# A change to a kernel

A Trainium2 kernel in raw Bass. Each change is traced through the code before it is run; then its result is given, and at the end why.

## The inputs

From the reference program:

~~~python
D_MODEL = 2048
BATCH = 1
SEQ = 256
DEPTH = 1
MEM_LEN = 256
MEM_HEADS = 4
MEM_HEAD_DIM = D_MODEL // MEM_HEADS
BLOCK_Q = 128
SB_HEADS = 8
SB_HEAD_DIM = D_MODEL // 16
SB_WIDTH = SB_HEADS * SB_HEAD_DIM
DIFF_HEADS = 8
DIFF_V_DIM = D_MODEL // 16
DIFF_QK_DIM = DIFF_V_DIM // 2
DIFF_Q_WIDTH = DIFF_HEADS * 2 * DIFF_QK_DIM
DIFF_WIDTH = DIFF_HEADS * DIFF_V_DIM
MIX_WIDTH = SB_WIDTH + DIFF_WIDTH
IN_SPLITS = (SB_WIDTH, SB_WIDTH, SB_WIDTH, DIFF_Q_WIDTH, DIFF_Q_WIDTH, DIFF_WIDTH)
IN_WIDTH = sum(IN_SPLITS)
ROPE_DIM = DIFF_QK_DIM // 4
ROPE_THETA = 500000.0
PEER_HEADS = 8
N_KEYS = 128
N_EXPERTS = N_KEYS * N_KEYS
PEER_TOPK = 16
PEER_QUERY_DIM = 256
PEER_HALF = PEER_QUERY_DIM // 2
PEER_TOKEN_BLOCK = 128
LN_EPS = 1e-5
RMS_EPS = 1e-6
DEEPNORM_ALPHA = (2 * DEPTH) ** 0.25
DEEPNORM_BETA = (8 * DEPTH) ** -0.25
kernel_name = "hybrid_stickbreak_diffattn_peer_deepnorm"
_drawn_inputs = setup_inputs
def setup_inputs(seed: int = 0) -> dict:
    key = jax.random.key(seed)
    ks = jax.random.split(key, 24)
    f32 = jnp.float32
    beta = DEEPNORM_BETA
    nrm = lambda k, shape: jax.random.normal(k, shape, dtype=f32)
    col_scale = jnp.concatenate([jnp.ones((2 * SB_WIDTH,), f32), beta * jnp.ones((SB_WIDTH,), f32),
                                 jnp.ones((2 * DIFF_Q_WIDTH,), f32), beta * jnp.ones((DIFF_WIDTH,), f32)])
    mkv_scale = jnp.concatenate([jnp.ones((D_MODEL,), f32), beta * jnp.ones((D_MODEL,), f32)])
    return {
        "x": nrm(ks[0], (BATCH, SEQ, D_MODEL)),
        "mem": nrm(ks[1], (BATCH, MEM_LEN, D_MODEL)),
        "w_in": nrm(ks[2], (DEPTH, D_MODEL, IN_WIDTH)) * (D_MODEL ** -0.5) * col_scale,
        "sb_norm_gain": 1.0 + 0.02 * nrm(ks[3], (DEPTH, SB_HEADS, SB_HEAD_DIM)),
        "df_lambda": 0.1 * nrm(ks[4], (DEPTH, 4, DIFF_QK_DIM)),
        "df_subln_gain": 1.0 + 0.02 * nrm(ks[5], (DEPTH, DIFF_V_DIM)),
        "w_o": nrm(ks[6], (DEPTH, MIX_WIDTH, D_MODEL)) * (MIX_WIDTH ** -0.5) * beta,
        "ln1_gain": 1.0 + 0.02 * nrm(ks[7], (DEPTH, D_MODEL)),
        "ln1_bias": 0.02 * nrm(ks[8], (DEPTH, D_MODEL)),
        "w_mq": nrm(ks[9], (DEPTH, D_MODEL, D_MODEL)) * (D_MODEL ** -0.5),
        "w_mkv": nrm(ks[10], (DEPTH, D_MODEL, 2 * D_MODEL)) * (D_MODEL ** -0.5) * mkv_scale,
        "w_mo": nrm(ks[11], (DEPTH, D_MODEL, D_MODEL)) * (D_MODEL ** -0.5) * beta,
        "ln2_gain": 1.0 + 0.02 * nrm(ks[12], (DEPTH, D_MODEL)),
        "ln2_bias": 0.02 * nrm(ks[13], (DEPTH, D_MODEL)),
        "w_pq": nrm(ks[14], (DEPTH, D_MODEL, PEER_HEADS * PEER_QUERY_DIM)) * (D_MODEL ** -0.5),
        "peer_sub_keys": nrm(ks[15], (DEPTH, 2, N_KEYS, PEER_HALF)) * (PEER_HALF ** -0.5),
        "peer_u": nrm(ks[16], (DEPTH, N_EXPERTS, D_MODEL)) * (D_MODEL ** -0.5),
        "peer_v": nrm(ks[17], (DEPTH, N_EXPERTS, D_MODEL)) * beta,
        "ln3_gain": 1.0 + 0.02 * nrm(ks[18], (DEPTH, D_MODEL)),
        "ln3_bias": 0.02 * nrm(ks[19], (DEPTH, D_MODEL)),
    }
def setup_inputs(seed=0):
    import zlib
    import numpy as np
    out = dict(_drawn_inputs(seed))
    spreads = {}
    factors = {'df_lambda': 3.234,
     'ln3_gain': 23.036,
     'ln3_bias': 23.541,
     'df_subln_gain': 2.676,
     'sb_norm_gain': 2.927}
    for name, (base, spread) in spreads.items():
        noise = np.random.default_rng([zlib.crc32(name.encode()), seed]).standard_normal(out[name].shape)
        drawn = base * np.exp(spread * noise) if base else spread * noise
        out[name] = __import__('jax').numpy.asarray(drawn.astype(out[name].dtype))
    for name, factor in factors.items():
        out[name] = (out[name] * factor).astype(out[name].dtype)
    return out
~~~

## The kernel

This version passes the check below. Parts that the changes do not touch are left out, as marked.

~~~python
import math
from collections import namedtuple
from contextlib import ExitStack
import concourse.bass as bass
from concourse import mybir
F32 = mybir.dt.float32
F32R = mybir.dt.float32r
U32 = mybir.dt.uint32
ALU = mybir.AluOpType
ACT = mybir.ActivationFunctionType
AX_X = mybir.AxisListType.X
P = 128
BANK = 512
# ... lines 14 to 19 left out
class Steps:
    def __init__(self, eng, sem):
        self.eng, self.sem, self.base, self.n = eng, sem, 0, 0
# ... lines 23 to 25 left out
    def wait(self, but=0):
        self.eng.wait_ge(self.sem, self.base + self.n - but)
    def enter(self, i, per):
        self.start, self.per = self.base + self.n, per
        self.base, self.n = self.start + i * per, 0
    def leave(self, times):
        assert self.n == self.per, (self.n, self.per)
        self.base, self.n = self.start + times * self.per, 0
def layer_program(nc, x, mem, w_in, sb_gain, df_lambda, df_gain, w_o, ln1_g, ln1_b, w_mq, w_mkv,
                  w_mo, ln2_g, ln2_b, w_pq, sub_keys, peer_u, peer_v, ln3_g, ln3_b, rope, out):
    D = x.shape[2]
    NT = x.shape[1] // P
    T = NT * P
    KB = D // P
    SK = 2
    NS = KB // SK
    NP = D // BANK
    SBH, DH = sb_gain.shape[1], sb_gain.shape[2]
# ... lines 44 to 47 left out
    NKEY = sub_keys.shape[2]
# ... lines 49 to 51 left out
    SB_SCALE, DF_SCALE, M_SCALE = DH ** -0.5, QD ** -0.5, (D // MH) ** -0.5
    assert (P, T, KB, NP) == (DH, 2 * P, 16, 4) and NKEY == P and PH == SBH == 8
    x_rows = x[0].rearrange("(t p) n -> p t n", p=P)
    mem_rows = mem[0].rearrange("(t p) n -> p t n", p=P)
# ... lines 56 to 61 stand in the diff
        def sb(name, cols, dt=F32):
            return ctx.enter_context(nc.sbuf_tensor(name, [P, cols], dt))
        def sem(name):
            return ctx.enter_context(nc.semaphore(name))
        RC = NT * D
        RAW, SPLIT = 8, 4
        SC = SK * BANK
        base = -(-nc.sbuf_base // 32) * 32
        TEMPS = 5632
        MASKS = 3 * P + T
        arena = sb("arena", 7 * RC + (RAW + 2 * SPLIT) * SC + TEMPS + MASKS + SBW)
# ... lines 73 to 80 stand in the diff
        ring = at("weight_ring", 0, RING)
        ta = at("temps", TA, TEMPS)
        ta_parts = at("temp_parts", TA, TEMPS, F32R)
        masks = at("masks", TA + TEMPS, MASKS)
        sbg = at("sb_gains", TA + TEMPS + MASKS, SBW)
        mask_parts = at("mask_parts", TA + TEMPS, MASKS, F32R)
        sbg_parts = at("sb_gain_parts", TA + TEMPS + MASKS, SBW, F32R)
        before, neg_after, neg_ones = [masks[:, n * P:(n + 1) * P] for n in range(3)]
# ... lines 89 to 92 left out
        def rows(r):
            return r[:, :].rearrange("p (t n) -> p t n", t=NT)
        def parts(hi, lo):
            return [[r[:, k * T:(k + 1) * T] for k in range(KB)] for r in (hi, lo)]
        def mixed_rest(k):
            kind, b, hh = k // SBH, k % SBH // 2, k % 2
# ... lines 99 to 110 left out
        x_in, mkT, x2 = rows(r5), blocks(r5), rows(r5)
        mem_in, mv, key_scores = rows(r6), rows(r6), rows(r6)
        def slots(r, n, first=0):
            return [r[:, (first + s) * SC:(first + s + 1) * SC] for s in range(n)]
        raw, w_hi, w_lo = slots(ring, RAW), slots(split_ring, SPLIT), slots(split_ring, SPLIT, SPLIT)
        UW = KB // 2 * P
        US = 3
# ... lines 118 to 132 stand in the diff
        v_hi, v_lo = [[parts_at] + [r5_parts[:, 2 * HALF + n * QTR:2 * HALF + (n + 1) * QTR]] +
                      [p3[:, (4 + 2 * s + n) * QTR:(5 + 2 * s + n) * QTR] for s in range(2)]
                      for n, parts_at in enumerate((mask_parts[:, 0:QTR], sbg_parts[:, SBW - QTR:SBW]))]
# ... lines 136 to 148 stand in the diff
        keysT = sb("keysT", 2 * NKEY)
        iota = sb("iota", TOPK)
        small = sb("small", 128)
# ... lines 152 to 157 stand in the diff
        k_st = ta[:, 0:512]
        df_st = ta[:, 512:1536].rearrange("p (t q c) -> p t q c", t=NT, q=2)
        ZC = 3 * P
        e_z = [ta[:, 1536 + n * ZC:1536 + (n + 1) * ZC] for n in range(2)]
        sp_z = [ta[:, 2304 + n * ZC:2304 + (n + 1) * ZC] for n in range(2)]
        sb_n = ta[:, 1536:2048].rearrange("p (b c) -> p b c", b=4)
# ... lines 164 to 195 left out
        ps = ctx.enter_context(nc.psum_tensor("ps", [P, 8, BANK], F32))
        def bank(b, n=1):
            return ps[:, b:b + n, :].rearrange("p b c -> p (b c)")
        x_landed = [sem(f"x_landed{q}") for q in range(NP)]
# ... lines 200 to 217 left out
        z_landed, gb_landed = sem("z_landed"), sem("gb_landed")
# ... lines 219 to 223 left out
        ks_ready, ks_copied = sem("ks_ready"), sem("ks_copied")
        spilled, x2_landed = sem("spilled"), sem("x2_landed")
        zeros_set, zeroed, g_added = sem("zeros_set"), sem("zeroed"), sem("g_added")
        sc_ready, top_ready, ntop_ready, gexp_ready = sem("sc_ready"), sem("top_ready"), sem("ntop_ready"), sem("gexp_ready")
        gsum_ready, gate_ready, idx_ready = sem("gsum_ready"), sem("gate_ready"), sem("idx_ready")
        u_landed = [sem(f"u_landed{s}") for s in range(US)]
        u_turned, u_hi_ready, u_lo_ready, u_used = sem("u_turned"), sem("u_hi_ready"), sem("u_lo_ready"), sem("u_used")
        gelu_ready = sem("gelu_ready")
        g_landed, e_scaled = [sem(f"g_landed{s}") for s in range(2)], sem("e_scaled")
# ... lines 233 to 238 stand in the diff
        IN_PAIRS = w_in.shape[2] // (2 * BANK)
        MKV0 = IN_PAIRS
        WO0 = MKV0 + w_mkv.shape[2] // (2 * BANK)
        MQ0 = WO0 + NP // 2
        MO0 = MQ0 + NP // 2
        PQ0 = MO0 + NP // 2
# ... lines 245 to 250 left out
        def _(sp):
            def load_x(qs):
                for q in qs:
                    cols = slice(q * BANK, (q + 1) * BANK)
                    sp.dma_start(x_in[:, :, cols], x_rows[:, :, cols]).then_inc(x_landed[q], 16)
            def load_pair(w, i, pair, first=False):
                for j in range(PS):
                    if not (first and j < RAW):
                        sp.wait_ge(lo_ready, pair * PS + (j + 1 - RAW))
                    cols = w[0][:, bass.ds(i * 2 * BANK + (j // NS) * BANK, BANK)]
                    src = cols.rearrange("(s k p) n -> s p k n", s=NS, p=P)[j % NS]
                    dst = raw[j % RAW].rearrange("p (k n) -> p k n", k=SK)
                    sp.dma_start(dst, src).then_inc(w_landed[j % RAW], 16)
# ... lines 264 to 267 left out
            sp.dma_start(mem_in, mem_rows).then_inc(mem_landed, 16)
# ... lines 269 to 273 left out
            def load_query_weights(pair, js):
                rows_of = w_pq[0].rearrange("(m q k s) n -> m q s k n", m=2, q=4, k=KB // 2)
                for j in js:
                    sp.wait_ge(lo_ready, (PQ0 + pair) * PS + (j + 1 - RAW))
                    m, k = j % NS // 4, SK * (j % 4)
                    cols = slice((2 * pair + j // NS) * BANK, (2 * pair + j // NS + 1) * BANK)
                    for q in range(4):
                        dst = raw[j % RAW][32 * q:32 * q + 32, :].rearrange("p (k n) -> p k n", k=SK)
                        sp.dma_start(dst, rows_of[m][q][:, k:k + SK, cols]).then_inc(w_landed[j % RAW], 16)
# ... lines 283 to 288 stand in the diff
                src = peer_u[0][bass.ds(i * P, P), h * (D // 2):(h + 1) * (D // 2)]
                src = src.rearrange("(c r) (q x) -> q r c x", c=4, q=4)
# ... lines 291 to 297 stand in the diff
            for u in range(US, 8):
                sp.wait_ge(u_turned, u - US + 1)
                load_u(u // 2, u % 2, u % US)
            with sp.Fori(0, (UNITS - 8) // 6 - 0) as n:
                for k in range(6):
                    u = 8 + k
                    sp.wait_ge(u_turned, n * 6 + (u - US + 1))
                    load_u(n * 3 + u // 2, u % 2, u % US)
            for u in range(8 + (UNITS - 8) // 6 * 6, UNITS):
# ... lines 307 to 313 stand in the diff
                        sp.wait_ge(u_turned, UNITS - n)
                    elif first:
                        sp.wait_ge(u_used, UNITS)
                    else:
                        sp.wait_ge(v_lo_ready, i * 4 + (2 * n + 2 - 8))
                    sp.dma_start(v_raw[2 * b + n], peer_v[0][bass.ds(i * NKEY, NKEY), n * HALF:(n + 1) * HALF])\
                        .then_inc(v_landed[2 * b + n], 16)
            sp.wait_ge(g_added, NT * PH * TOPK * 16)
# ... lines 322 to 325 left out
            with sp.Fori(1, NKEY // 2) as i:
                for b in range(2):
                    sp.wait_ge(e_scaled, i * 2 + (b - 1))
                    load_gates(i * 2 + b, b)
                    load_v(i * 2 + b, b)
            for n in range(2 * NT):
                t, cols = n // 2, slice(n % 2 * D // 2, (n % 2 + 1) * D // 2)
                sp.wait_ge(y_ready, n + 1)
                sp.dma_start(out_rows[:, t, cols], y_out[:, t, cols]).then_inc(y_stored, 16)
            sp.wait_ge(y_stored, 16 * 2 * NT)
        @block.tensor
        def _(pe):
# ... lines 338 to 345 left out
            def slices(kind, js, pair, acts, par, spare):
                b0 = 2 * par
                for j in js:
# ... lines 349 to 352 left out
                    for k in range(SK):
                        kk = j % NS * SK + k
                        a_hi, a_lo = acts[0][kk], acts[1][kk]
                        first, last = kk == 0, kk == KB - 1
# ... lines 357 to 362 left out
                        else:
                            for nb in range(4):
                                for n, (a, w) in enumerate(((a_hi, hi), (a_lo, hi), (a_hi, lo))):
                                    m = nc.tensor.matmul(ps[:, b0 + nb // 2, (nb % 2) * T:(nb % 2 + 1) * T],
# ... lines 367 to 369 left out
                                                         skip_group_check=True)
# ... lines 371 to 397 left out
            def attention_body(b, kind):
# ... lines 399 to 427 left out
                for hh in range(2):
                    pe.wait_ge(sp_ready, b * 2 + hh + 1)
                    nc.tensor.matmul(ps[:, 2 + hh, 0:ZC], neg_after[:, :], sp_z[hh], start=True, stop=False,
                                     skip_group_check=True)
                    nc.tensor.matmul(ps[:, 2 + hh, P:T], neg_ones[:, :], sp_z[hh][:, T:ZC], start=False, stop=True,
                                     skip_group_check=True).then_inc(stick_ready, 1)
# ... lines 434 to 522 left out
            def key_products(pair, s):
# ... lines 524 to 529 left out
                m.then_inc(ks_ready, 1)
# ... lines 531 to 534 left out
                slices("cols", range(10, 16), pair, x2T, 1, 1)
                key_products(pair, 1)
            def native_unit(i, h, slot, b):
# ... lines 538 to 567 stand in the diff
                    m = nc.tensor.matmul(ps[:, 4 * t + q, :], e[:, c], v, start=first and n == 0, stop=False,
                                         skip_group_check=True)
                return m
            def last_block(i, b):
                pe.wait_ge(e_lo_ready, i + 1)
# ... lines 573 to 576 left out
                        m = products(t, q, b)
                    m.then_inc(v_used, 2)
            def mix_block(i, b, first=False):
# ... lines 580 to 585 stand in the diff
                    for t in range(NT):
                        m = products(t, q, b, first)
                    m.then_inc(v_used, 1)
            pe.wait_ge(gelu_ready, NKEY - 1 + HELD)
            for b in range(2):
                mix_block(b, b, first=b == 0)
            with pe.Fori(1, NKEY // 2 - 1) as i:
# ... lines 593 to 598 stand in the diff
            steps = Steps(act, act_step)
            act.dma_start(rope_cs[:, :].rearrange("p (t c) -> p t c", t=NT),
                          rope.rearrange("(t p) c -> p t c", p=P)).then_inc(small_landed, 16)
            act.dma_start(lam_in, df_lambda[0].rearrange("a d -> (a d)").partition_broadcast(P)).then_inc(small_landed, 16)
            act.dma_start(sbg[:, :], sb_gain[0].rearrange("h d -> (h d)").partition_broadcast(P)).then_inc(small_landed, 16)
            act.dma_start(dfg[:, :], df_gain[0].partition_broadcast(P)).then_inc(small_landed, 16)
            act.sem_inc(proj_taken, CREDIT)
            act.sem_inc(ks_copied, CREDIT)
            act.sem_inc(oT_copied, CREDIT)
            act.sem_inc(gelu_ready, HELD)
            act.sem_inc(pT_copied, CREDIT)
            def copy_turned(dst, nth, groups):
                for g in groups:
                    act.wait_ge(turned, nth + g + 1)
                    nc.scalar.activation(dst[:, g * 2 * T:(g + 1) * 2 * T], ps[:, 4 + (nth + g) % 4, :],
                                         ACT.Copy).then_inc(turned_hi, 1)
# ... lines 615 to 623 left out
            def split_hi(pair, js, start=False):
                for j in js:
# ... lines 626 to 632 left out
                    nc.scalar.activation(w_hi[j % SPLIT], raw[j % RAW], ACT.Copy).then_inc(hi_ready, 1)
            def take(kind, dst, col, pair, s, b0):
                act.wait_ge(w_used, pair * PS + (s + 1) * NS)
                if kind == "rows":
                    nc.scalar.activation(dst[:, :, bass.ds(col, BANK)], ps[:, b0:b0 + 2, :],
                                         ACT.Copy).then_inc(proj_taken, 1)
                else:
                    nc.scalar.activation(dst[:, bass.ds(col, 2 * BANK)], bank(b0, 2), ACT.Copy).then_inc(proj_taken, 1)
# ... lines 641 to 659 left out
            def attention_body(b, kind):
# ... lines 661 to 685 left out
                dst, width = (r5, 2 * BANK) if kind == "cols" else (mv, BANK)
# ... lines 687 to 740 left out
            nc.scalar.activation(keysT[:, :], ps[:, 7, 0:2 * NKEY], ACT.Copy).then_inc(keysT_copied, 1)
            copy_turned_whole(p1, 24, [xw[:, g * 2 * T:(g + 1) * 2 * T] for g in range(8)])
            def copy_scores(n, tk, panels=NP):
                act.wait_ge(ks_copied, panels + CREDIT)
                nc.scalar.activation(tk.sc, r6[:, bass.ds(n * 2 * NKEY, 2 * NKEY)], ACT.Copy).then_inc(sc_ready, 1)
            def gate_exps(n, tk):
                act.wait_ge(top_ready, n + 1)
                nc.scalar.activation(tk.ntop, tk.top[:, 0:1], ACT.Copy, scale=-1.0).then_inc(ntop_ready, 1)
                act.wait_ge(ntop_ready, n + 1)
                nc.scalar.activation(tk.top, tk.top, ACT.Exp, bias=tk.ntop, accum_out=tk.gsum).then_inc(gexp_ready, 1)
            def gate_shares(n, tk):
                act.wait_ge(gexp_ready, n + 1)
                act.wait_ge(gsum_ready, n + 1)
                nc.scalar.activation(gate_all[:, bass.ds(n * TOPK, TOPK)], tk.top, ACT.Copy, scale=tk.gsum).then_inc(gate_ready, 1)
            for i in range(NP // 2):
                def take_scores(s):
                    act.wait_ge(ks_ready, i * 2 + s + 1)
                    nc.scalar.activation(key_scores[:, :, bass.ds((i * 2 + s) * BANK, BANK)],
                                         ps[:, 4 + 2 * s:6 + 2 * s, :], ACT.Copy).then_inc(ks_copied, 1)
                def take_queries(s):
# ... lines 761 to 763 left out
                    nc.scalar.activation(pq_st[s].rearrange("p b t -> p (b t)"), bank(2 * s, 2),
                                         ACT.Copy).then_inc(proj_taken, 1)
# ... lines 766 to 780 left out
                else:
# ... lines 782 to 786 left out
                    split_hi(PQ0 + i, range(12, 16))
                    gate_shares(1, tk_first)
                    take_queries(1)
# ... lines 790 to 816 stand in the diff
                gate_shares(n, tk)
            act.preload_act_table_set("gelu_and_others")
            with act.Fori(0, SPREAD - MOVED) as m:
                spread_search(m, tk_first)
            with act.Fori(SPREAD - MOVED, SPREAD) as m:
                spread_search(m, tk_last)
            act.preload_act_table_set("gelu_and_others")
            done = NATIVE + SPREAD * PER
            with act.Fori(0, (UNITS - 4 - done) // 6) as n:
                for b in range(3):
                    for h in range(2):
                        unit_hi(n * 6 + (done + 3 + 2 * b + h), (2 * b + h) % US)
                    take_hidden(n * 3 + (done // 2 + b), b)
            unit_hi(UNITS - 1, (UNITS - 1) % US)
            take_hidden(NKEY - 2, (NKEY - 2) % 3)
            def expert_parts(i, b, first=False):
# ... lines 833 to 839 stand in the diff
                if not first:
                    act.wait_ge(v_used, i * 4 + (q - 3))
                nc.scalar.activation(v_hi[q], v_raw[2 * b + q // 2][:, q % 2 * QTR:(q % 2 + 1) * QTR],
                                     ACT.Copy).then_inc(v_hi_ready, 1)
            def v_parts(pair, b, last=False):
                i = pair * 2 + b
                for q in range(4):
                    v_part(i, pair, b, q)
                    if q == 1 and not last:
                        expert_parts(i + 1, 1 - b)
            act.wait_ge(u_turned, UNITS)
            v_part(0, 0, 0, 0, first=True)
            act.wait_ge(u_used, UNITS - 1)
            expert_parts(0, 0, True)
            v_part(0, 0, 0, 1, first=True)
            take_hidden(NKEY - 1, (NKEY - 1) % 3)
            expert_parts(1, 1, True)
# ... lines 857 to 863 stand in the diff
            v_parts(NKEY // 2 - 1, 1, last=True)
        @block.gpsimd
        def _(pool):
            steps = Steps(pool, pool_step)
            pool.sem_inc(o_normed, CREDIT)
            for dst, v in ((ident, 0.0), (before, 1.0), (neg_after, -1.0), (neg_ones, -1.0), (causal, 0.0)):
# ... lines 870 to 885 left out
            pool.sem_inc(consts_ready, 1)
# ... lines 887 to 894 left out
            def power(src, dst, nth):
                pool.wait_ge(ms_ready, nth)
                nc.gpsimd.tensor_tensor(dst, src, nhalf, ALU.pow).then_inc(rms_ready, 1)
# ... lines 898 to 902 left out
            def stage(b):
                nc.gpsimd.tensor_copy(k_st, r1[:, bass.ds(b * 2 * T + SBH * T, 2 * T)]).then_inc(k_staged, 1)
                src = df_qk.rearrange("p t (q c) -> p t q c", q=2)[:, :, :, bass.ds(b * 2 * P, 2 * P)]
# ... lines 906 to 920 left out
            for n, (g, b) in enumerate(((ln1_g, ln1_b), (ln2_g, ln2_b))):
                if n:
                    pool.wait_ge(x_ready, 4 * n)
                pool.dma_start(gain_b, g[0].partition_broadcast(P)).then_inc(gb_landed, 16)
                if n == 0:
                    pool.dma_start(bias_b, b[0].partition_broadcast(P)).then_inc(gb_landed, 16)
                else:
                    for c in range(8):
                        src = b[0].rearrange("(c k s) -> c k s", c=8, s=32)[c]
                        pool.dma_start(by_mixed(bias_b)[:, c // 4, :, c % 4], src.partition_broadcast(P)).then_inc(gb_landed, 16)
                pool.wait_ge(var_ready, n + 1)
                nc.gpsimd.tensor_tensor(rstd, veps, nhalf[:, 0:NT], ALU.pow).then_inc(rstd_ready, 1)
                for g in range(8):
# ... lines 934 to 936 left out
                    src = xw[:, g * 2 * T:(g + 1) * 2 * T] if n else whole[g % 4]
                    nc.gpsimd.tensor_tensor(lo, src, hi.bitcast(F32), ALU.subtract).then_inc(turned_lo_ready, 1)
                if n == 0:
                    pool.wait_ge(cT_ready, MH)
                    pool.dma_start(keys_in.rearrange("p (s d) -> p s d", s=2),
# ... lines 942 to 947 stand in the diff
                if n:
                    pool.wait_ge(g_added, n * TOPK * 16)
                carry_wait()
# ... lines 951 to 963 stand in the diff
                nc.gpsimd.tensor_tensor(rstd[:, t:t + 1], veps[:, t:t + 1], nhalf[:, 0:1], ALU.pow).then_inc(rstd_ready, 1)
        @block.vector
        def _(dve):
# ... lines 967 to 970 left out
            def turned_lo(dst, nth, groups):
                for g in groups:
                    hi, lo = [r[:, g * 2 * T:(g + 1) * 2 * T] for r in dst]
                    dve.wait_ge(turned_hi, nth + g + 1)
                    nc.vector.tensor_tensor(lo, ps[:, 4 + (nth + g) % 4, :], hi.bitcast(F32),
                                            ALU.subtract).then_inc(turned_taken, 1)
            def split_lo(pair, js):
                for j in js:
                    dve.wait_ge(hi_ready, pair * PS + j + 1)
                    nc.vector.tensor_tensor(w_lo[j % SPLIT], raw[j % RAW], w_hi[j % SPLIT].bitcast(F32),
                                            ALU.subtract).then_inc(lo_ready, 1)
# ... lines 982 to 991 left out
            dve.sem_inc(roped, 1)
# ... lines 993 to 1106 left out
            def norm(z, dst, nth):
# ... lines 1108 to 1112 left out
                dve.wait_ge(gb_landed, (32, 32 + 16 + 128)[nth])
                for q in range(NP):
# ... lines 1115 to 1126 left out
                    for t in range(NT):
                        steps.wait(but=NT - 1 - t)
                        now, bias = dst[:, t, cols], bias_b[:, cols]
                        if nth:
                            now, bias = [by_mixed(a)[:, q // 2, :, 2 * (q % 2):2 * (q % 2) + 2] for a in (dst[:, t], bias_b)]
# ... lines 1132 to 1139 left out
            for h in range(MH):
# ... lines 1141 to 1143 left out
                nc.vector.tensor_scalar(nmx[:, 2 * h:2 * h + 2], mx[:, 2 * h:2 * h + 2], -M_SCALE, None,
                                        ALU.mult).then_inc(cmax_ready, 1)
# ... lines 1146 to 1152 left out
            for g in range(KB // 2):
                hi, lo = [r[:, g * 2 * T:(g + 1) * 2 * T] for r in (p1, p3)]
                dve.wait_ge(co_hi, g + 1)
                nc.vector.tensor_tensor(lo, ps[:, 4 + g % 4, :], hi.bitcast(F32), ALU.subtract).then_inc(co_copied, 1)
            residual(x1, x1, MO0)
            norm(x1, x2, 1)
            def turn_unit(u, slot, nth, held=True):
                dve.wait_ge(u_landed[slot], nth * 64)
                if held:
# ... lines 1162 to 1169 stand in the diff
                both = [slice(s * NKEY, (s + 1) * NKEY) for s in range(2)]
                first = [slice(16 * s, 16 * s + 8) for s in range(2)]
                second = [slice(16 * s + 8, 16 * s + 16) for s in range(2)]
# ... lines 1173 to 1222 left out
                nc.vector.tensor_scalar(idx_all[:, bass.ds(n * TOPK, TOPK)], tk.idxf, float(T), token[:, bass.ds(n, 1)],
                                        ALU.mult, ALU.add).then_inc(idx_ready, 1)
            GROUPS = 13
# ... lines 1226 to 1231 left out
                dve.wait_ge(sc_ready, n + 1)
                search(n, tk_first, rest_between)
                split_lo(PQ0, [20 + 8 * n])
# ... lines 1235 to 1287 stand in the diff
                    nc.vector.tensor_tensor(v_lo[q], v_raw[2 * b + q // 2][:, q % 2 * QTR:(q % 2 + 1) * QTR],
                                            v_hi[q].bitcast(F32), ALU.subtract).then_inc(v_lo_ready, 1)
                    if q == 0 and not last:
                        scale(i + 1, 1 - b)
# ... lines 1292 to 1302 stand in the diff
                    dve.wait_ge(x2_landed, 256)
                chunk = [slice(q * BANK, (q + 1) * BANK) for q in range(NP)]
                for q in range(NP + 1):
                    if q < NP:
                        steps.did(nc.vector.scalar_tensor_tensor(out=y_out[:, t, chunk[q]], in0=x2_back[:, t, chunk[q]], scalar=ALPHA,
                                                                 in1=ps[:, 4 * t + q, :], op0=ALU.mult, op1=ALU.add))
                    if q > 0:
                        steps.wait(but=int(q < NP))
# ... lines 1311 to 1313 left out
                nc.vector.tensor_scalar(veps[:, t:t + 1], mvar[:, t, 1:2], LN_EPS, None, ALU.add).then_inc(var_ready, 1)
                dve.wait_ge(gb_landed, 208)
# ... lines 1316 to 1320 left out
                for n, c in enumerate(halves_of):
                    steps.wait(but=1 - n)
                    nc.vector.scalar_tensor_tensor(out=y_out[:, t, c], in0=y_out[:, t, c], scalar=rstd[:, t:t + 1],
                                                   in1=bias3_b[:, c], op0=ALU.mult, op1=ALU.add).then_inc(y_ready, 1)
# ... lines 1325 to 1347 left out
~~~

## The check

Each version is built for the chip and then run in the instruction-level simulator with its race detector on. The run must end, and the outputs must be finite and agree with the reference within bounds. A version can fail by a data race, a semaphore race, a deadlock, NaN or inf, wrong values, a read of memory that it has not written, or a refusal by the build. The simulator fills memory that was never written with NaN and refuses most reads of bytes that still belong to an earlier tile.

## Change 1, to the kernel above

~~~diff
--- before.py
+++ after.py
@@ -56,6 +56,7 @@
     out_rows = out[0].rearrange("(t p) n -> p t n", p=P)
     gates_dram = nc.dram_tensor("gates_scratch", (P * P * T,), F32, kind="Internal").ap()
     x2_dram = nc.dram_tensor("x2_scratch", (P, NT * D), F32, kind="Internal").ap()
+    picked_dram = nc.dram_tensor("x2_picked_scratch", (32, D), F32, kind="Internal").ap()
     gates_by_one = gates_dram.rearrange("(e one) -> e one", one=1)
     gates_by_expert = gates_dram.rearrange("(e t) -> e t", t=T)
     with ExitStack() as ctx:
@@ -73,8 +74,7 @@
         def at(name, col, cols, dt=F32):
             return nc.alloc_sbuf_tensor_at(name, [P, cols], dt, offset=base + 4 * col)
         RING = (RAW + 2 * SPLIT) * SC
-        HOME = {0: RING, 2: RING + RC, 4: RING + 2 * RC, 6: RING + 3 * RC, 1: RING + 4 * RC, 3: RING + 5 * RC,
-                5: RING + 6 * RC}
+        HOME = {n: RING + s * RC for s, n in enumerate((2, 4, 6, 0, 1, 3, 5))}
         TA = RING + 7 * RC
         r0, r1, r2, r3, r4, r5, r6 = [at(f"region{n}", HOME[n], RC) for n in range(7)]
         p0, p1, p3, p4 = [at(f"parts{n}", HOME[n], RC, F32R) for n in (0, 1, 3, 4)]
@@ -118,15 +118,27 @@
         UNITS = 2 * NKEY
         SEARCHES = NT * PH
         EARLY, DENSE = 2, 2
-        SPREAD, MOVED = SEARCHES - EARLY - DENSE, 2
+        SPREAD, MOVED = SEARCHES - EARLY - DENSE, 3
         NATIVE = 6 * DENSE
         PER = 18
+        PLAIN = (3, 7)
+        PICKED = 32
+        ET = T - PICKED
+        LINES = 2 * P * PICKED // P
+        dot_after = {6 + 2 * c: c for c in range(LINES // 2)}
+        ACTED = 72
+        add_after = {ACTED + 2 + c * 8 // 5: c for c in range(LINES // 2)}
+        def split_rank(y):
+            body, y = y // PER, y % PER
+            return body * (PER - 2 * len(PLAIN)) + y - 2 * sum(2 * b + 1 < y for b in PLAIN)
+        def is_split(y):
+            return y % PER // 2 not in PLAIN
         u_raw = [at(f"u_raw{s}", HOME[5] + s * UW, UW) for s in range(US)]
         u_t = [at(f"u_turned{s}", HOME[5] + (US + s) * UW, UW) for s in range(US)]
         u_lo = [at(f"u_lo{s}", HOME[5] + (US + s) * UW, UW, F32R) for s in range(US)]
         u_hi = [at(f"u_hi{s}", HOME[5] + (2 * US + s) * UW, UW, F32R) for s in range(US)]
         xw = r0
-        E = at("experts", 0, NKEY * T)
+        E = at("experts", 0, NKEY * ET)
         HALF, QTR = D // 2, D // 4
         r5_parts = at("parts5", HOME[5], RC, F32R)
         v_raw = [r5[:, s * HALF:(s + 1) * HALF] for s in range(2)] + [r3[:, s * HALF:(s + 1) * HALF] for s in range(2)]
@@ -136,13 +148,15 @@
         e_hi, e_lo = [[ta_parts[:, 4096 + (2 * n + s) * T:4096 + (2 * n + s + 1) * T] for s in range(2)]
                       for n in range(2)]
         g_ring = [ta[:, 5120 + s * T:5120 + (s + 1) * T] for s in range(2)]
-        gain3_b, bias3_b = ta[:, 0:D], ta[:, D:2 * D]
-        x2_back = rows(r1)
+        x2_back, y_out = rows(at("x2_back", 0, RC)), rows(at("y_out", RC, RC))
+        ends = at("last_gain_bias", 2 * RC, 2 * D)
+        gain3_b, bias3_b = ends[:, 0:D], ends[:, D:2 * D]
+        lines = [r0[:, s * D:(s + 1) * D] for s in range(2)] + [ta[:, s * D:(s + 1) * D] for s in range(2)]
+        x2_four, line_sum = r1[:, 0:D], r1[:, D:2 * D]
         def by_mixed(a):
             return a.rearrange("p (h k q s) -> p h k q s", h=2, q=4, s=32)
         def mixed_parts(q):
             return [(slice((2 * q + n) * T, (2 * q + n + 1) * T), 2 * (q % 2) + n) for n in range(2)]
-        y_out = rows(r0)
         ident = sb("ident", P)
         rope_cs = sb("rope_cs", NT * 2 * ROT)
         dfg = sb("dfg", DH)
@@ -152,6 +166,9 @@
         token = sb("token", NT * PH)
         idx_all = sbg[:, 0:NT * P].bitcast(U32)
         gate_all = sbg[:, NT * P:2 * NT * P]
+        fold, pick_of = keysT[:, 0:P], keysT[:, P:2 * P].bitcast(U32)
+        line_of, line_gate = rope_cs[:, 0:PICKED].bitcast(U32), rope_cs[:, PICKED:2 * PICKED]
+        line_dot, line_act = dfg[:, 0:PICKED], dfg[:, PICKED:2 * PICKED]
         cos2 = rope_cs[:, :].rearrange("p (t c) -> p t c", t=NT)[:, :, 0:ROT]
         sin2 = rope_cs[:, :].rearrange("p (t c) -> p t c", t=NT)[:, :, ROT:2 * ROT]
         HR = ROT // 2
@@ -233,6 +250,10 @@
         v_landed = [sem(f"v_landed{s}") for s in range(4)]
         e_hi_ready, e_lo_ready, v_hi_ready, v_lo_ready = sem("e_hi_ready"), sem("e_lo_ready"), sem("v_hi_ready"), sem("v_lo_ready")
         v_used = sem("v_used")
+        pick_ready, pick_landed, x2_four_landed = sem("pick_ready"), sem("pick_landed"), sem("x2_four_landed")
+        fold_set, pad_set = sem("fold_set"), sem("pad_set")
+        line_landed = [sem(f"line_landed{s}") for s in range(4)]
+        line_used, line_acted, line_weighed = sem("line_used"), sem("line_acted"), sem("line_weighed")
         waited, waited_dve = sem("waited"), sem("waited_dve")
         y_ready, y_stored = sem("y_ready"), sem("y_stored")
         PS = 2 * NS
@@ -283,6 +304,9 @@
             load_query_weights(0, range(12))
             sp.wait_ge(x_ready, 2 * NP)
             sp.dma_start(x2_dram, r5[:, :]).then_inc(spilled, 16)
+            for c in range(8):
+                dst = picked_dram.rearrange("t (c k s) -> t c k s", c=8, s=32)[:, c]
+                sp.dma_start(dst, by_mixed(x2[P - PICKED:P, 1, :])[:, c // 4, :, c % 4]).then_inc(spilled, 16)
             load_query_weights(0, range(12, PS))
             load_query_weights(1, range(PS))
             def load_u(i, h, slot):
@@ -291,7 +315,7 @@
                 for q in range(4):
                     dst = u_raw[slot][32 * q:32 * q + 32, :].rearrange("p (c x) -> p c x", c=4)
                     sp.dma_start(dst, src[q]).then_inc(u_landed[slot], 16)
-            sp.wait_ge(spilled, 16)
+            sp.wait_ge(spilled, 16 * 9)
             sp.wait_ge(turned, 32)
             for u in range(US):
                 load_u(u // 2, u % 2, u)
@@ -307,7 +331,7 @@
                 sp.wait_ge(u_turned, u - US + 1)
                 load_u(u // 2, u % 2, u % US)
             def load_gates(i, b):
-                sp.dma_start(g_ring[b], gates_by_expert[bass.ds(i * P, P), :]).then_inc(g_landed[b], 16)
+                sp.dma_start(g_ring[b][:, 0:ET], gates_by_expert[bass.ds(i * P, P), 0:ET]).then_inc(g_landed[b], 16)
             def load_v(i, b, first=False):
                 for n in range(2):
                     if first and b == 0:
@@ -538,30 +562,42 @@
                 pe.wait_ge(u_turned, i * 2 + (h + 1))
                 for k in range(KB // 2):
                     kk = h * (KB // 2) + k
-                    m = nc.tensor.matmul(ps[:, b, 0:T], u_t[slot][:, k * P:(k + 1) * P], xw[:, kk * T:(kk + 1) * T],
+                    m = nc.tensor.matmul(ps[:, b, 0:ET], u_t[slot][:, k * P:(k + 1) * P], xw[:, kk * T:kk * T + ET],
                                          start=kk == 0, stop=kk == KB - 1)
                 m.then_inc(u_used, 1)
-            def split_unit(i, h, slot, b):
-                pe.wait_ge(u_lo_ready, i * 2 + (h + 1 - NATIVE))
+            def split_unit(rank, h, slot, b):
+                pe.wait_ge(u_lo_ready, rank + (h + 1))
                 for k in range(KB // 2):
                     kk = h * (KB // 2) + k
                     c = slice(k * P, (k + 1) * P)
                     for n, (u, x) in enumerate(((u_hi[slot], x2T[0]), (u_hi[slot], x2T[1]), (u_lo[slot], x2T[0]))):
-                        m = nc.tensor.matmul(ps[:, b, 0:T], u[:, c], x[kk], start=kk == 0 and n == 0,
+                        m = nc.tensor.matmul(ps[:, b, 0:ET], u[:, c], x[kk][:, 0:ET], start=kk == 0 and n == 0,
                                              stop=kk == KB - 1 and n == 2)
                 m.then_inc(u_used, 1)
-            def expert_block(unit_kind, i, b):
+            def plain_block(i, b):
                 pe.wait_ge(gelu_ready, i + 1)
                 for h in range(2):
-                    unit_kind(i, h, (2 * b + h) % US, b)
-            with pe.Fori(0, DENSE) as n:
+                    native_unit(i, h, (2 * b + h) % US, b)
+            def split_block(i, b, rank):
+                pe.wait_ge(gelu_ready, i + 1)
+                for h in range(2):
+                    split_unit(rank, h, (2 * b + h) % US, b)
+            with pe.Fori(0, DENSE) as m:
                 for b in range(3):
-                    expert_block(native_unit, n * 3 + b, b)
-            with pe.Fori(0, NKEY // 3 - DENSE) as n:
+                    plain_block(m * 3 + b, b)
+            with pe.Fori(0, SPREAD) as m:
+                for b in range(PER // 2):
+                    i = m * (PER // 2) + (NATIVE // 2 + b)
+                    if b in PLAIN:
+                        plain_block(i, b % 3)
+                    else:
+                        split_block(i, b % 3, m * split_rank(PER) + split_rank(2 * b))
+            done = NATIVE // 2 + SPREAD * PER // 2
+            with pe.Fori(0, (NKEY - done) // 3) as m:
                 for b in range(3):
-                    expert_block(split_unit, n * 3 + (NATIVE // 2 + b), b)
-            for i in range(NKEY - NKEY % 3, NKEY):
-                expert_block(split_unit, i, i % 3)
+                    split_block(m * 3 + (done + b), b, m * 6 + (split_rank(SPREAD * PER) + 2 * b))
+            for i in range(NKEY - (NKEY - done) % 3, NKEY):
+                split_block(i, i % 3, split_rank(SPREAD * PER) + 2 * (i - done))
             def products(t, q, b, first=False):
                 c = slice(t * P, (t + 1) * P)
                 for n, (e, v) in enumerate(((e_hi[b], v_hi[q]), (e_hi[b], v_lo[q]), (e_lo[b], v_hi[q]))):
@@ -580,6 +616,8 @@
                 for q in range(4):
                     if q == 0:
                         pe.wait_ge(e_lo_ready, i + 1)
+                    if first and q == 0:
+                        pe.wait_ge(pad_set, 1)
                     if first and q == 1:
                         pe.wait_ge(gelu_ready, NKEY + HELD)
                     pe.wait_ge(v_lo_ready, i * 4 + (q + 1))
@@ -593,6 +631,11 @@
                 for b in range(2):
                     mix_block(i * 2 + b, b)
             mix_block(NKEY - 2, 0)
+            pe.wait_ge(fold_set, 5)
+            pe.wait_ge(line_used, LINES)
+            for q in range(4):
+                nc.tensor.matmul(ps[:, 4 + q, :], fold, line_sum[:, q * BANK:(q + 1) * BANK], start=False, stop=False,
+                                 skip_group_check=True)
             last_block(NKEY - 1, 1)
         @block.scalar
         def _(act):
@@ -790,27 +833,33 @@
                     take_scores(1)
             def take_hidden(i, b):
                 act.wait_ge(u_used, i * 2 + 2)
-                nc.scalar.activation(E[:, bass.ds(i * T, T)], ps[:, b, 0:T], ACT.Gelu).then_inc(gelu_ready, 1)
+                nc.scalar.activation(E[:, bass.ds(i * ET, ET)], ps[:, b, 0:ET], ACT.Gelu).then_inc(gelu_ready, 1)
             def unit_hi(u, slot):
                 act.wait_ge(u_turned, u + 1)
                 nc.scalar.activation(u_hi[slot][:, :], u_t[slot][:, :], ACT.Copy).then_inc(u_hi_ready, 1)
             act.preload_act_table_set("gelu_and_others")
-            with act.Fori(0, DENSE) as m:
+            for m in range(DENSE):
                 n = m + EARLY
+                last = m == DENSE - 1
                 copy_scores(n, tk_first)
                 for b in range(3):
                     take_hidden(m * 3 + b, b)
                     if b == 1:
                         gate_exps(n, tk_first)
+                        if last:
+                            for u in range(NATIVE, NATIVE + 2):
+                                unit_hi(u, u % US)
+                if last:
+                    unit_hi(NATIVE + 2, (NATIVE + 2) % US)
                 gate_shares(n, tk_first)
-            for u in range(NATIVE, NATIVE + 3):
-                unit_hi(u, u % US)
             def spread_search(m, tk):
                 n = m + (EARLY + DENSE)
                 copy_scores(n, tk)
                 for b in range(PER // 2):
                     for h in range(2):
-                        unit_hi(m * PER + (NATIVE + 3 + 2 * b + h), (2 * b + h) % US)
+                        y = 3 + 2 * b + h
+                        if is_split(y):
+                            unit_hi(m * PER + (NATIVE + y), (2 * b + h) % US)
                     take_hidden(m * (PER // 2) + (NATIVE // 2 + b), b % 3)
                     if b == 5:
                         gate_exps(n, tk)
@@ -833,7 +882,7 @@
                 act.wait_ge(e_scaled, i + 1)
                 if not first:
                     act.wait_ge(v_used, i * 4 - 4)
-                nc.scalar.activation(e_hi[b], E[:, bass.ds(i * T, T)], ACT.Copy).then_inc(e_hi_ready, 1)
+                nc.scalar.activation(e_hi[b][:, 0:ET], E[:, bass.ds(i * ET, ET)], ACT.Copy).then_inc(e_hi_ready, 1)
             def v_part(i, pair, b, q, first=False):
                 if q % 2 == 0:
                     act.wait_ge(v_landed[2 * b + q // 2], pair * 16 + 16)
@@ -857,7 +906,12 @@
             for q in range(2, 4):
                 v_part(0, 0, 0, q, first=True)
             v_parts(0, 1)
-            with act.Fori(1, NKEY // 2 - 1) as pair:
+            with act.Fori(1, ACTED // 2) as pair:
+                for b in range(2):
+                    v_parts(pair, b)
+            act.wait_ge(line_used, LINES // 2)
+            nc.scalar.activation(line_act, line_dot, ACT.Gelu).then_inc(line_acted, 1)
+            with act.Fori(ACTED // 2, NKEY // 2 - 1) as pair:
                 for b in range(2):
                     v_parts(pair, b)
             v_parts(NKEY // 2 - 1, 0)
@@ -942,6 +996,13 @@
                                    sub_keys[0].rearrange("s n d -> n s d")).then_inc(keys_landed, 16)
             def carry_wait():
                 pool.sem_inc(waited, 1)
+            pool.wait_ge(ks_ready, NP)
+            pool.memset(fold, 0.0).then_inc(fold_set, 1)
+            pool.wait_ge(fold_set, 1)
+            for j in range(4):
+                d = slice(32 * j, 32 * j + 32)
+                nc.gpsimd.tensor_copy(fold[d, P - 32:P], ident[d, d]).then_inc(fold_set, 1)
+            pool.wait_ge(fold_set, 5)
             for n in range(NT * PH):
                 pool.wait_ge(idx_ready, n + 1)
                 pool.wait_ge(gate_ready, n + 1)
@@ -951,13 +1012,34 @@
                 for j in range(n * TOPK, (n + 1) * TOPK):
                     pool.indirect_dma_start(gates_by_one, bass.IndirectOffsetOnAxis(ap=idx_all[:, j:j + 1], axis=0),
                                             gate_all[:, j:j + 1], None, compute_op=ALU.add).then_inc(g_added, 16)
+            pool.wait_ge(pick_ready, 1)
+            for j in range(4):
+                to, of = slice(32 * j, 32 * j + 32), slice(P - PICKED, P)
+                pool.dma_start(line_of[to], pick_of[of, 32 * j:32 * j + 32]).then_inc(pick_landed, 16)
+                pool.dma_start(line_gate[to], gate_all[of, P + 32 * j:P + 32 * j + 32]).then_inc(pick_landed, 16)
+            pool.wait_ge(u_used, UNITS - 1)
+            for e in e_hi + e_lo:
+                m = pool.memset(e[:, ET:T].bitcast(F32), 0.0)
+            m.then_inc(pad_set, 1)
             pool.wait_ge(u_used, UNITS)
-            pool.dma_start(gain3_b, ln3_g[0].partition_broadcast(P)).then_inc(gb_landed, 16)
-            pool.dma_start(bias3_b, ln3_b[0].partition_broadcast(P)).then_inc(gb_landed, 16)
-            for t in range(NT):
-                for c in range(8):
-                    src = by_mixed(x2_dram[:, t * D:(t + 1) * D])[:, c // 4, :, c % 4]
-                    dst = x2_back[:, t, c * T:(c + 1) * T].rearrange("p (k s) -> p k s", s=32)
+            for j in range(4):
+                pool.dma_start(x2_four[32 * j:32 * j + 32, :], picked_dram).then_inc(x2_four_landed, 16)
+            pool.wait_ge(pick_landed, 128)
+            for c in range(LINES):
+                if c >= 4:
+                    pool.wait_ge(line_used, c - 3)
+                carry_wait()
+                k = c % PICKED
+                pool.indirect_dma_start(lines[c % 4], None, (peer_u if c < PICKED else peer_v)[0],
+                                        bass.IndirectOffsetOnAxis(ap=line_of[:, k:k + 1], axis=0)).then_inc(line_landed[c % 4], 16)
+                if c == LINES // 2 + 12:
+                    pool.wait_ge(e_lo_ready, 64)
+                    pool.dma_start(gain3_b, ln3_g[0].partition_broadcast(P)).then_inc(gb_landed, 16)
+                    pool.dma_start(bias3_b, ln3_b[0].partition_broadcast(P)).then_inc(gb_landed, 16)
+                if LINES // 2 + 12 <= c < LINES // 2 + 28:
+                    t, q = divmod(c - LINES // 2 - 12, 8)
+                    src = by_mixed(x2_dram[:, t * D:(t + 1) * D])[:, q // 4, :, q % 4]
+                    dst = x2_back[:, t, q * T:(q + 1) * T].rearrange("p (k s) -> p k s", s=32)
                     pool.dma_start(dst, src).then_inc(x2_landed, 16)
             for t in range(NT):
                 pool.wait_ge(var_ready, 3 + t)
@@ -1162,8 +1244,8 @@
                     dve.wait_ge(u_used, u - (US - 1))
                 nc.vector.transpose(u_t[slot][:, :].rearrange("p (k c r) -> p c k r", k=KB // 2, c=4),
                                     u_raw[slot][:, :].rearrange("p (c k s) -> p c k s", c=4, k=KB // 2)).then_inc(u_turned, 1)
-            def unit_lo(u, slot):
-                dve.wait_ge(u_hi_ready, u - (NATIVE - 1))
+            def unit_lo(rank, slot):
+                dve.wait_ge(u_hi_ready, rank + 1)
                 nc.vector.tensor_tensor(u_lo[slot][:, :], u_t[slot][:, :], u_hi[slot][:, :].bitcast(F32),
                                         ALU.subtract).then_inc(u_lo_ready, 1)
             def search(n, tk, gap):
@@ -1235,53 +1317,58 @@
             split_lo(PQ0, range(13 + 8 * EARLY, 2 * PS))
             for u in range(US):
                 turn_unit(u, u, 1, held=False)
-            with dve.Fori(0, DENSE) as m:
-                steps.enter(m, GROUPS)
+            turned_at = (2, 4, 6, 9, 11, 13)
+            for m in range(DENSE):
                 def turn_between(k):
                     steps.wait()
-                    if k in (2, 4, 6, 9, 11, 13):
-                        j = (2, 4, 6, 9, 11, 13).index(k)
-                        turn_unit(m * 6 + (US + j), j % US, m * 2 + (2 + j // US))
-                    else:
-                        dve.sem_inc(waited_dve, 1)
+                    if k in turned_at:
+                        u = m * 6 + US + turned_at.index(k)
+                        turn_unit(u, u % US, u // US + 1)
+                    elif m == DENSE - 1 and k in (12, 14):
+                        u = NATIVE + (k - 12) // 2
+                        unit_lo(u - NATIVE, u % US)
                 dve.wait_ge(sc_ready, m + (EARLY + 1))
-                dve.sem_inc(waited_dve, 1)
                 search(m + EARLY, tk_first, turn_between)
-            steps.leave(DENSE)
             def turn_and_lo(k, m, order=lambda: None):
                 u = NATIVE + US + k
+                split = is_split(k + 2)
+                if not split:
+                    order()
                 turn_unit(m * PER + u, u % US, m * (PER // US) + (u // US + 1))
-                order()
-                unit_lo(m * PER + (u - 1), (u - 1) % US)
+                if split:
+                    order()
+                    unit_lo(m * split_rank(PER) + split_rank(k + 2), (u - 1) % US)
             def spread_search(m, tk):
                 for k in range(PER - 15):
                     turn_and_lo(k, m)
                 turn_and_lo(PER - 15, m, lambda: dve.wait_ge(sc_ready, m + (EARLY + DENSE + 1)))
                 search(m + (EARLY + DENSE), tk, lambda k: turn_and_lo(PER - 15 + k, m, steps.wait))
-            for u in range(NATIVE, NATIVE + 2):
-                unit_lo(u, u % US)
             for first, end, tk in ((0, SPREAD - MOVED, tk_first), (SPREAD - MOVED, SPREAD, tk_last)):
                 with dve.Fori(first, end) as m:
                     steps.enter(m - first if first else m, GROUPS)
                     spread_search(m, tk)
                 steps.leave(end - first)
+            dve.wait_ge(idx_ready, SEARCHES)
+            nc.vector.tensor_scalar(pick_of[P - PICKED:P, :], idx_all[P - PICKED:P, P:2 * P], 8, None,
+                                    ALU.logical_shift_right).then_inc(pick_ready, 1)
             done = NATIVE + SPREAD * PER
+            ranked = split_rank(SPREAD * PER)
             with dve.Fori(0, (UNITS - 4 - done) // 6) as n:
                 for k in range(6):
                     u = done + US + k
                     turn_unit(n * 6 + u, u % US, n * 2 + (u // US + 1))
-                    unit_lo(n * 6 + (u - 1), (u - 1) % US)
+                    unit_lo(n * 6 + (ranked + US + k - 1), (u - 1) % US)
             u = UNITS - 1
             turn_unit(u, u % US, u // US + 1)
-            unit_lo(u - 1, (u - 1) % US)
-            unit_lo(u, u % US)
+            unit_lo(ranked + u - 1 - done, (u - 1) % US)
+            unit_lo(ranked + u - done, u % US)
             def scale(i, b):
                 dve.wait_ge(g_landed[b], i // 2 * 16 + 16 if isinstance(i, int) else i * 8 + (16 - 8 * b))
-                now = E[:, bass.ds(i * T, T)]
-                nc.vector.tensor_tensor(now, now, g_ring[b], ALU.mult).then_inc(e_scaled, 1)
+                now = E[:, bass.ds(i * ET, ET)]
+                nc.vector.tensor_tensor(now, now, g_ring[b][:, 0:ET], ALU.mult).then_inc(e_scaled, 1)
             def rests(i, b, last=False):
                 dve.wait_ge(e_hi_ready, i + 1)
-                nc.vector.tensor_tensor(e_lo[b], E[:, bass.ds(i * T, T)], e_hi[b].bitcast(F32), ALU.subtract)\
+                nc.vector.tensor_tensor(e_lo[b][:, 0:ET], E[:, bass.ds(i * ET, ET)], e_hi[b][:, 0:ET].bitcast(F32), ALU.subtract)\
                     .then_inc(e_lo_ready, 1)
                 for q in range(4):
                     dve.wait_ge(v_hi_ready, i * 4 + (q + 1))
@@ -1292,11 +1379,34 @@
             dve.wait_ge(gelu_ready, 1 + HELD)
             scale(0, 0)
             dve.wait_ge(gelu_ready, NKEY - 1 + HELD)
-            with dve.Fori(0, NKEY // 2 - 1) as i:
-                for b in range(2):
-                    rests(i * 2 + b, b)
-            rests(NKEY - 2, 0)
-            rests(NKEY - 1, 1, last=True)
+            def line_here(c):
+                dve.wait_ge(line_landed[c % 4], c // 4 * 16 + 16)
+            def dot_line(c):
+                if c == 0:
+                    dve.wait_ge(x2_four_landed, 64)
+                line_here(c)
+                nc.vector.tensor_tensor_reduce(lines[c % 4], lines[c % 4], x2_four, 1.0, 0.0, ALU.mult, ALU.add,
+                                               line_dot[:, c:c + 1]).then_inc(line_used, 1)
+            def add_line(c):
+                line_here(LINES // 2 + c)
+                if c == 0:
+                    dve.wait_ge(line_weighed, 1)
+                    m = nc.vector.tensor_scalar(line_sum, lines[c % 4], line_dot[:, c:c + 1], None, ALU.mult)
+                else:
+                    dve.wait_ge(line_used, LINES // 2 + c)
+                    m = nc.vector.scalar_tensor_tensor(out=line_sum, in0=lines[c % 4], scalar=line_dot[:, c:c + 1],
+                                                       in1=line_sum, op0=ALU.mult, op1=ALU.add)
+                m.then_inc(line_used, 1)
+            for i in range(NKEY):
+                rests(i, i % 2, last=i == NKEY - 1)
+                if i in dot_after:
+                    dot_line(dot_after[i])
+                if i == ACTED + 1:
+                    dve.wait_ge(line_acted, 1)
+                    dve.wait_ge(pick_landed, 128)
+                    nc.vector.tensor_tensor(line_dot, line_act, line_gate, ALU.mult).then_inc(line_weighed, 1)
+                if i in add_after:
+                    add_line(add_after[i])
             for t in range(NT):
                 dve.wait_ge(v_used, NKEY * 4 - 2 + 2 * t)
                 if t == 0:
~~~

### Trace

1. The diff, in order.
- `picked_dram` (32, 2048) is added in DRAM.
- `HOME` is reordered to 2, 4, 6, 0, 1, 3, 5.
- `MOVED` goes from 2 to 3. `PLAIN`, `PICKED`=32, `ET`=224, `LINES`=64, `ACTED`=72 and `split_rank` are added, and E shrinks to 128*224 columns.
- `x2_back`, `y_out` and the last gain and bias move onto E. `lines`, `x2_four` and `line_sum` take r0, ta and r1.
- `fold` and `pick_of` take keysT, `line_of` and `line_gate` take rope_cs, and `line_dot` and `line_act` take dfg.
- Twelve semaphores are added.
- SP gets eight more spills, a wait of 144 and 224-wide gate loads.
- PE gets plain blocks inside the spread, ranks, a pad wait and four fold matmuls.
- ACT unrolls DENSE, skips plain units and gets one Gelu.
- Pool gets fold, pick copies, pad memsets, 64 gathers and moved final loads.
- DVE gets unrolled DENSE, ranks, a shift, dots and adds.

2. Layout. RING=16384 and RC=4096, so r2=16384, r4=20480, r6=24576, r0=28672, r1=32768, r3=36864, r5=40960, TA=45056. E ends at 28672, exactly where r0 begins, so `xw = r0` is never overwritten by E. The arena total does not change.

3. Does E reach live scores in r6? r6 begins at block 24576/224=109.7. The last `copy_scores` (n=15) runs on ACT at the head of body m=11, before `take_hidden` of block 105. DVE waits for its `sc_ready` before the later `unit_lo`, PE waits for their `u_lo_ready`, and `take_hidden` waits for PE's `u_used` before it writes r6, so this closes.

4. Where `tk_first` lies is left out. E now reaches r2 at block 73, where it was 80, and r4 at 91.4, where it was 96. Before, `tk_first` served up to block 95, so it cannot have been in r2 and may be in r4. With MOVED=3 it serves m=0..8, blocks up to 86, which is below 91. `tk_last` was live while old E covered columns 0..29184, so it was outside old r0 as well. One more body uses it; what stands there at body 9 is not printed.

5. Ranks. Plain offsets are y%18 in {6,7,14,15}. split_rank(8)=8-2=6, (16)=12, (17)=13, (18)=14 and (216)=168. ACT issues units 12, 13, 14 in DENSE, then y=3..20 per body with plain ones skipped. DVE `unit_lo` covers 12 and 13 at gaps 12 and 14 of m=1, then y=k+2 per body. K=16 gives y=18, rank 14, and the next body begins at y=2, rank 14+2. Tail: n=0,k=0 is unit 230, rank 168+3-1=170, and 230-228=2 agrees. Units 254 and 255 get 194 and 195. PE blocks 126 and 127 use 168+24 and 168+26. All three engines agree.

6. Slots. `turn_unit` waits `u_used >= u-2`, so unit u-3 has been read. A plain unit reads `u_t` after `u_turned`, and no `unit_lo` writes the aliased `u_lo` in between because `split` is false. PE slot `(2*b+h)%US` with b=i%3 matches u%3. The body holds 9 blocks, a multiple of 3.

7. Could the new DENSE order lock? ACT in m=1 does take 3, take 4, gate_exps, hi 12, hi 13, take 5, hi 14, gate_shares. DVE needs hi 12 at gap 12. Is `top_ready` given before that? In the passing spread body, `unit_lo` of y=15 at gap 10 needed a hi issued behind `gate_exps`, so `top_ready` must come no later than about gap 10. Turn 12 at gap 9 needs u_used 10, which is PE block 4. HELD is set in a left-out line; with one credit per hidden bank, of which there are three, block 4 needs only take 1. Turn 14 at gap 13 needs block 5, which needs take 2. Spread K=0 needs hi 14, issued before `gate_shares`. No cycle is found.

8. In spread, K=6 turns y=9 and needs y=6 used. That is plain, turned at K=3, and its block waits only for the body's take 0. Block 0's last lo was at K=17 of the previous body (or gap 14). The search's `order` still precedes the next search operation in both arms. This closes.

9. DVE steps: DENSE is unrolled without `enter`, so `n` grows from its base. The next `enter` takes `base + n` as start, and each Fori body still counts 13. Consistent.

10. Picks. idx = e*256+token with token<256, so shifting by 8 gives e. Values stay under 2^22, exact in fp32, and the shift acts on raw bits as the Trainium skill's page on DVE scalar operands and raw-bit mode says. Columns 128..255, partitions 96..127 are tokens 224..255. `line_of` partition 32j+i holds experts 32j..32j+31 of token 224+i, and `line_gate` holds the same columns. `pick_landed` 128 is eight DMAs. rope_cs is 64 columns, an exact fit.

11. keysT reuse. Pool memsets `fold` after `ks_ready >= NP`, four increments, all from `key_products`. `pick_of` follows all searches. fold[32j+i, 96+i]=1, so the matmul gives row 96+i the sum over j. `fold_set` reaches 5, and PE waits 5.

12. x2. `picked_dram` column c*256+k*32+s comes from mixed (c//4, k, c%4, s), the same mapping as the final reload, so rows are natural and match peer_u. SP waits 9*16 before r5 is overwritten. Pool reads after u_used 256, which descends from that wait.

13. Gathers. c uses slot c%4 and waits `line_used >= c-3`, the release of c-4. `line_here` waits c//4*16+16, ending at 256. One DMA per slot is in flight. r0, r1 and ta[0:4096] are written after `u_used >= UNITS`. v parts sit in masks, sbg 512.., r3 and r5, clear of gate_all at 256..511.

14. Cycle between ACT and DVE? Dots follow i=6..68. ACT waits for 32 after issuing block 71 and e_hi of 72. DVE reaches i=68 from those. DVE waits `line_acted` only after rests(73), whose v_hi come after the Gelu. The adds sit at 74..123. PE waits 64 after mix_block(126), later than i=123. Open.

15. `line_dot` is overwritten after `line_acted`, so ACT's read is done. Add c waits 32+c, its predecessor. The first add waits `line_weighed`. This respects the Trainium skill's VectorE warning that DRAIN does not secure a same-engine read.

16. Tail buffers. x2_back covers E blocks 0..18 and `ends` 36..54. Both are loaded after `e_lo_ready >= 64`, which follows ACT's e_hi read of the same blocks. There are sixteen loads over c=44..59, 256 in all. gb_landed is 32+144+32=208. y_out is written after the `v_used` wait.

17. Pads: four memsets at columns 224..255, after u_used 255 and after all gates and indices. The increment is on the last one. The GPSIMD page has each core work in order and the last completion join all eight, so earlier ones are done. PE waits `pad_set` before the first product. The `.bitcast(F32)` write feeds F32R matmuls; whether the builder objects to that producer, the Trainium skill does not say. `tensor_tensor_reduce` with these arguments is likewise not documented there; its operands are SBUF fp32 starting at partition 0.

18. Fold matmuls write banks 4..7 with start=False after products set the bits, so they add. The other rows of t=1 receive zeros times finite sums. `last_block` then signals `v_used` after them, in PE order.

19. Nothing printed fails. The riskiest access is the E reuse by x2_back and `ends` while E is still in use, closed by `pool.wait_ge(e_lo_ready, 64)`. The remaining doubt is the left-out placement of `tk_last` and the builder's view of the F32 memset and the reduce call. The forecast is a pass.

Verdict before the run: it passes the check (chance of passing: 77 in 100).

### Result

The version passed the check. It also gave the right result on a Trainium2 chip.

## Why change 1 passed

A near version failed with a data race:

~~~text
RaceCondition: Serialization hazard (Pool instruction with Q7 core 0 reading SBUF partitions 32-47 then Pool instruction with Q7 core 2 reading SBUF partitions 32-47): the earlier instruction is Pool instruction #88 and engine Pool is only synchronized with Pool instructions through #86 when the current instruction issues; two Q7 cores both reading, or both writing, the same 16 SBUF partitions at the same time can corrupt data and hang the Pool engine (seen on trn2 hardware). Make the Pool engine wait for the earlier instruction's completion before it issues the current one.
Earlier instruction:
[cut]
~~~

From that version to this one:

~~~diff
--- before.py
+++ after.py
@@ -632,5 +632,5 @@
                     mix_block(i * 2 + b, b)
             mix_block(NKEY - 2, 0)
-            pe.wait_ge(fold_set, 6)
+            pe.wait_ge(fold_set, 5)
             pe.wait_ge(line_used, LINES)
             for q in range(4):
@@ -1003,5 +1003,5 @@
                 d = slice(32 * j, 32 * j + 32)
                 nc.gpsimd.tensor_copy(fold[d, P - 32:P], ident[d, d]).then_inc(fold_set, 1)
-            pool.sem_inc(fold_set, 1)
+            pool.wait_ge(fold_set, 5)
             for n in range(NT * PH):
                 pool.wait_ge(idx_ready, n + 1)
@@ -1332,7 +1332,10 @@
             def turn_and_lo(k, m, order=lambda: None):
                 u = NATIVE + US + k
+                split = is_split(k + 2)
+                if not split:
+                    order()
                 turn_unit(m * PER + u, u % US, m * (PER // US) + (u // US + 1))
-                order()
-                if is_split(k + 2):
+                if split:
+                    order()
                     unit_lo(m * split_rank(PER) + split_rank(k + 2), (u - 1) % US)
             def spread_search(m, tk):
~~~

The place easiest to break is the hand-over on Pool from the `fold` copies to the work after them. The j=1 copy reads `ident[d, d]` from partition 32. Cores count from the operand's start, so core 0 reads partitions 32-47. In a Pool instruction that starts at partition 0, core 2 reads those partitions. Consecutive Pool instructions do not hold the cores back from each other, and the message calls two cores reading the same 16 partitions at once a hazard.

The near version had `pool.sem_inc(fold_set, 1)` after the copies. That signals PE but makes Pool wait for nothing, and `idx_ready` and `gate_ready` come from other engines. The message says Pool was synchronized only through #86. Likely #86 is the memset, covered by `pool.wait_ge(fold_set, 1)`, and #88 the j=1 copy. The later instruction is not named.

Here `pool.wait_ge(fold_set, 5)` counts one memset and four copies, so every copy has completed before the loop begins. PE's wait falls from 6 to 5 because the extra increment is gone. Among themselves the copies read separate 32-partition blocks. The rule comes from the message, and the GPSIMD page's warning about consecutive Pool instructions supports it.

The trace in hindsight. The forecast was right, but no step tested the Pool wait after the copies. Of `fold_set`, step 11 checked only the count and PE's wait, and step 19 named the E reuse as the riskiest access. Steps 5 to 8 and 12 to 16 closed the ranks, slots, cycles and reused regions, and their numbers recount.

Step 4 rested on the left-out placement of `tk_first` and `tk_last`, and step 7 on a guess of three credits for `HELD`. The pass settles for this build the doubts of step 17: the F32 memset through `.bitcast(F32)` feeding F32R matmuls, and the `tensor_tensor_reduce` call, are accepted.

To carry over. When a change adds Pool compute instructions whose operands start at a partition other than 0, map Q7 cores from each start partition, and check that a wait or an explicit drain on Pool itself covers their completion before a Pool instruction in which another core also reads, or also writes, the same 16 partitions.
